# Paged decode attention: the query-key product of the sample rows, its engine and the timing of its page and query loads

A Trainium2 kernel in raw Bass, reviewed for correctness before it was run.

## The reference

~~~python
import math
import jax, jax.numpy as jnp
from jax import lax
import numpy as np
D_MODEL = 1024
BATCH = 1
SEQ = 2048
DEPTH = 1
DEC_BATCH = 8
DEC_SEQ = 1
PAST_LEN = 512
PAGE_SIZE = 128
PLE_DIM = 256
LRU_WIDTH = 512
LRU_BLOCKS = 8
LRU_BLOCK = LRU_WIDTH // LRU_BLOCKS
CONV_WIDTH = 4
ATT_HEADS = 4
ATT_HD = 64
ATT_WIDTH = ATT_HEADS * 2 * ATT_HD
MIX_WIDTH = LRU_WIDTH + ATT_WIDTH
IN_WIDTH = 2 * LRU_WIDTH + 3 * ATT_WIDTH
SPLITS = (LRU_WIDTH, 2 * LRU_WIDTH, 2 * LRU_WIDTH + ATT_WIDTH, 2 * LRU_WIDTH + 2 * ATT_WIDTH)
ROT_DIM = ATT_HD // 4
ROPE_THETA = 500000.0
Q_BLOCK = 128
D_FF = -(-8 * D_MODEL // (3 * 256)) * 256
NEG_INF = -1e30
kernel_name = 'hymba_rglru_diffattn_decode_step'
def _rmsnorm(x, g, eps=1e-6):
    xf = x.astype(jnp.float32)
    y = xf * lax.rsqrt(jnp.mean(xf * xf, axis=-1, keepdims=True) + eps)
    return (y * g.astype(jnp.float32)).astype(x.dtype)
def _rope(t, pos):
    half = ROT_DIM // 2
    inv = ROPE_THETA ** (-jnp.arange(0, ROT_DIM, 2, dtype=jnp.float32) / ROT_DIM)
    ang = pos.astype(jnp.float32)[:, None] * inv[None, :]
    cos = jnp.cos(ang)[None, :, None, :]
    sin = jnp.sin(ang)[None, :, None, :]
    tf = t.astype(jnp.float32)
    t1 = tf[..., :half]
    t2 = tf[..., half:ROT_DIM]
    out = jnp.concatenate([t1 * cos - t2 * sin, t2 * cos + t1 * sin, tf[..., ROT_DIM:]], axis=-1)
    return out.astype(t.dtype)
def _lin_combine(c1, c2):
    a1, b1 = c1
    a2, b2 = c2
    return a1 * a2, a2 * b1 + b2
def _diff_attend(q1, q2, k1, k2, v, q_pos, k_pos, lam):
    scale = ATT_HD ** -0.5
    mask = k_pos[None, :] <= q_pos[:, None]
    def probs(q, k):
        s = jnp.einsum('bqhd,bkhd->bhqk', q.astype(jnp.float32), k.astype(jnp.float32)) * scale
        return jax.nn.softmax(jnp.where(mask, s, NEG_INF), axis=-1)
    w = probs(q1, k1) - lam * probs(q2, k2)
    return jnp.einsum('bhqk,bkhe->bqhe', w, v.astype(jnp.float32))
def _attend(q1, q2, k1, k2, v, q_pos, k_pos, lam):
    b, sq = q1.shape[0], q1.shape[1]
    if sq <= Q_BLOCK or sq % Q_BLOCK != 0:
        return _diff_attend(q1, q2, k1, k2, v, q_pos, k_pos, lam)
    nb = sq // Q_BLOCK
    def split(t):
        return jnp.moveaxis(t.reshape((b, nb, Q_BLOCK) + t.shape[2:]), 1, 0)
    def one(args):
        qa, qb, qp = args
        return _diff_attend(qa, qb, k1, k2, v, qp, k_pos, lam)
    out = lax.map(one, (split(q1), split(q2), q_pos.reshape(nb, Q_BLOCK)))
    return jnp.moveaxis(out, 0, 1).reshape((b, sq) + out.shape[3:])
def _layer(x, p, conv_prev, h_prev, k_past, v_past, lw, lam_init):
    b, s, _ = x.shape
    past = 0 if k_past is None else k_past.shape[1]
    q_pos = past + jnp.arange(s, dtype=jnp.int32)
    h = _rmsnorm(x, lw['norm_pre_mix'])
    u = h @ lw['w_in']
    xl, gl, q, k, v = jnp.split(u, SPLITS, axis=-1)
    xpad = jnp.concatenate([conv_prev.astype(xl.dtype), xl], axis=1)
    xc = lw['conv_b'] + xpad[:, 0:s] * lw['conv_w'][0]
    for j in range(1, CONV_WIDTH):
        xc = xc + xpad[:, j:j + s] * lw['conv_w'][j]
    new_conv = xpad[:, -(CONV_WIDTH - 1):]
    xb = xc.reshape(b, s, LRU_BLOCKS, LRU_BLOCK)
    r = jax.nn.sigmoid(jnp.einsum('bsni,nij->bsnj', xb, lw['lru_w_a']) + lw['lru_b_a']).reshape(b, s, LRU_WIDTH)
    ig = jax.nn.sigmoid(jnp.einsum('bsni,nij->bsnj', xb, lw['lru_w_x']) + lw['lru_b_x']).reshape(b, s, LRU_WIDTH)
    log_a = -8.0 * r.astype(jnp.float32) * jax.nn.softplus(-lw['lru_L'].astype(jnp.float32))
    a = jnp.exp(log_a)
    bt = jnp.sqrt(-jnp.expm1(2.0 * log_a)) * (ig * xc).astype(jnp.float32)
    bt = bt.at[:, 0].add(a[:, 0] * h_prev.astype(jnp.float32))
    _, hs = lax.associative_scan(_lin_combine, (a, bt), axis=1)
    lru_out = hs.astype(x.dtype) * jax.nn.gelu(gl)
    new_h = hs[:, -1].astype(x.dtype)
    q = q.reshape(b, s, ATT_HEADS, 2, ATT_HD)
    k = k.reshape(b, s, ATT_HEADS, 2, ATT_HD)
    q1 = _rope(q[..., 0, :], q_pos)
    q2 = _rope(q[..., 1, :], q_pos)
    k_new = jnp.concatenate([_rope(k[..., 0, :], q_pos), _rope(k[..., 1, :], q_pos)], axis=-1)
    v_new = v.reshape(b, s, ATT_HEADS, 2 * ATT_HD)
    if k_past is None:
        k_all, v_all, k_pos = k_new, v_new, q_pos
    else:
        k_all = jnp.concatenate([k_past.astype(k_new.dtype), k_new], axis=1)
        v_all = jnp.concatenate([v_past.astype(v_new.dtype), v_new], axis=1)
        k_pos = jnp.arange(past + s, dtype=jnp.int32)
    f32 = jnp.float32
    lam = (jnp.exp(jnp.sum(lw['lambda_q1'].astype(f32) * lw['lambda_k1'].astype(f32)))
           - jnp.exp(jnp.sum(lw['lambda_q2'].astype(f32) * lw['lambda_k2'].astype(f32))) + lam_init)
    o = _attend(q1, q2, k_all[..., :ATT_HD], k_all[..., ATT_HD:], v_all, q_pos, k_pos, lam)
    o = _rmsnorm(o, lw['subln_g'], eps=1e-5) * (1.0 - lam_init)
    att_out = o.reshape(b, s, ATT_WIDTH).astype(x.dtype)
    mix = jnp.concatenate([lru_out, att_out], axis=-1) @ lw['w_out']
    x = x + _rmsnorm(mix, lw['norm_post_mix'])
    h = _rmsnorm(x, lw['norm_pre_ffn'])
    f = (jax.nn.silu(h @ lw['ffn_w_gate']) * (h @ lw['ffn_w_up'])) @ lw['ffn_w_down']
    x = x + _rmsnorm(f, lw['norm_post_ffn'])
    gate = jax.nn.sigmoid(x @ lw['ple_w_gate'])
    x = x + _rmsnorm(gate * (p @ lw['ple_w_proj']), lw['ple_norm'])
    return x, k_new, v_new, new_conv, new_h
def setup_inputs(seed: int = 0) -> dict:
    key = jax.random.key(seed)
    ks = jax.random.split(key, 40)
    f32 = jnp.float32
    n_pages = PAST_LEN // PAGE_SIZE
    n_used = DEC_BATCH * n_pages
    n_phys = n_used + max(1, n_used // 4)
    def nrm(k, shape, scale):
        return jax.random.normal(k, shape, f32) * scale
    def gain(k, shape):
        return 1.0 + 0.05 * jax.random.normal(k, shape, f32)
    page_table = jax.random.permutation(ks[0], n_phys)[:n_used].reshape(DEC_BATCH, n_pages).astype(jnp.int32)
    a0 = jax.random.uniform(ks[1], (DEPTH, LRU_WIDTH), f32, 0.9, 0.999)
    lru_L = jnp.log(a0) - jnp.log1p(-a0)
    return {
        'x_prompt': nrm(ks[2], (BATCH, SEQ, D_MODEL), 1.0),
        'x_sample': nrm(ks[3], (DEC_BATCH, DEC_SEQ, D_MODEL), 1.0),
        'cache_k': nrm(ks[4], (DEPTH, n_phys, PAGE_SIZE, ATT_HEADS, 2 * ATT_HD), 1.0),
        'cache_v': nrm(ks[5], (DEPTH, n_phys, PAGE_SIZE, ATT_HEADS, 2 * ATT_HD), 1.0),
        'state_conv': nrm(ks[6], (DEPTH, DEC_BATCH, CONV_WIDTH - 1, LRU_WIDTH), 1.0),
        'state_h': nrm(ks[7], (DEPTH, DEC_BATCH, LRU_WIDTH), 0.5),
        'page_table': page_table,
        'p_prompt': nrm(ks[8], (DEPTH, BATCH, SEQ, PLE_DIM), 1.0),
        'p_sample': nrm(ks[9], (DEPTH, DEC_BATCH, DEC_SEQ, PLE_DIM), 1.0),
        'norm_pre_mix': gain(ks[10], (DEPTH, D_MODEL)),
        'w_in': nrm(ks[11], (DEPTH, D_MODEL, IN_WIDTH), D_MODEL ** -0.5),
        'conv_w': nrm(ks[12], (DEPTH, CONV_WIDTH, LRU_WIDTH), CONV_WIDTH ** -0.5),
        'conv_b': nrm(ks[13], (DEPTH, LRU_WIDTH), 0.02),
        'lru_w_a': nrm(ks[14], (DEPTH, LRU_BLOCKS, LRU_BLOCK, LRU_BLOCK), LRU_BLOCK ** -0.5),
        'lru_b_a': nrm(ks[15], (DEPTH, LRU_BLOCKS, LRU_BLOCK), 0.02),
        'lru_w_x': nrm(ks[16], (DEPTH, LRU_BLOCKS, LRU_BLOCK, LRU_BLOCK), LRU_BLOCK ** -0.5),
        'lru_b_x': nrm(ks[17], (DEPTH, LRU_BLOCKS, LRU_BLOCK), 0.02),
        'lru_L': lru_L,
        'lambda_q1': nrm(ks[18], (DEPTH, ATT_HD), 0.1),
        'lambda_k1': nrm(ks[19], (DEPTH, ATT_HD), 0.1),
        'lambda_q2': nrm(ks[20], (DEPTH, ATT_HD), 0.1),
        'lambda_k2': nrm(ks[21], (DEPTH, ATT_HD), 0.1),
        'subln_g': gain(ks[22], (DEPTH, 2 * ATT_HD)),
        'w_out': nrm(ks[23], (DEPTH, MIX_WIDTH, D_MODEL), MIX_WIDTH ** -0.5),
        'norm_post_mix': gain(ks[24], (DEPTH, D_MODEL)),
        'norm_pre_ffn': gain(ks[25], (DEPTH, D_MODEL)),
        'ffn_w_gate': nrm(ks[26], (DEPTH, D_MODEL, D_FF), D_MODEL ** -0.5),
        'ffn_w_up': nrm(ks[27], (DEPTH, D_MODEL, D_FF), D_MODEL ** -0.5),
        'ffn_w_down': nrm(ks[28], (DEPTH, D_FF, D_MODEL), D_FF ** -0.5),
        'norm_post_ffn': gain(ks[29], (DEPTH, D_MODEL)),
        'ple_w_gate': nrm(ks[30], (DEPTH, D_MODEL, D_MODEL), D_MODEL ** -0.5),
        'ple_w_proj': nrm(ks[31], (DEPTH, PLE_DIM, D_MODEL), PLE_DIM ** -0.5),
        'ple_norm': gain(ks[32], (DEPTH, D_MODEL)),
    }
def reference(x_prompt, x_sample, cache_k, cache_v, state_conv, state_h, page_table, p_prompt, p_sample,
              norm_pre_mix, w_in, conv_w, conv_b, lru_w_a, lru_b_a, lru_w_x, lru_b_x, lru_L,
              lambda_q1, lambda_k1, lambda_q2, lambda_k2, subln_g, w_out, norm_post_mix,
              norm_pre_ffn, ffn_w_gate, ffn_w_up, ffn_w_down, norm_post_ffn,
              ple_w_gate, ple_w_proj, ple_norm):
    n_pages = page_table.shape[1]
    xp, xs = x_prompt, x_sample
    kps, vps, cps, hps, kss, vss, css, hss = [], [], [], [], [], [], [], []
    for i in range(DEPTH):
        lw = {
            'norm_pre_mix': norm_pre_mix[i], 'w_in': w_in[i], 'conv_w': conv_w[i], 'conv_b': conv_b[i],
            'lru_w_a': lru_w_a[i], 'lru_b_a': lru_b_a[i], 'lru_w_x': lru_w_x[i], 'lru_b_x': lru_b_x[i],
            'lru_L': lru_L[i], 'lambda_q1': lambda_q1[i], 'lambda_k1': lambda_k1[i],
            'lambda_q2': lambda_q2[i], 'lambda_k2': lambda_k2[i], 'subln_g': subln_g[i],
            'w_out': w_out[i], 'norm_post_mix': norm_post_mix[i], 'norm_pre_ffn': norm_pre_ffn[i],
            'ffn_w_gate': ffn_w_gate[i], 'ffn_w_up': ffn_w_up[i], 'ffn_w_down': ffn_w_down[i],
            'norm_post_ffn': norm_post_ffn[i], 'ple_w_gate': ple_w_gate[i], 'ple_w_proj': ple_w_proj[i],
            'ple_norm': ple_norm[i],
        }
        lam_init = 0.8 - 0.6 * math.exp(-0.3 * i)
        conv0 = jnp.zeros((xp.shape[0], CONV_WIDTH - 1, LRU_WIDTH), xp.dtype)
        h0 = jnp.zeros((xp.shape[0], LRU_WIDTH), jnp.float32)
        xp, kp, vp, cp, hp = _layer(xp, p_prompt[i], conv0, h0, None, None, lw, lam_init)
        db = xs.shape[0]
        k_past = cache_k[i][page_table].reshape(db, n_pages * PAGE_SIZE, ATT_HEADS, 2 * ATT_HD)
        v_past = cache_v[i][page_table].reshape(db, n_pages * PAGE_SIZE, ATT_HEADS, 2 * ATT_HD)
        xs, ksm, vsm, csm, hsm = _layer(xs, p_sample[i], state_conv[i], state_h[i], k_past, v_past, lw, lam_init)
        kps.append(kp); vps.append(vp); cps.append(cp); hps.append(hp)
        kss.append(ksm); vss.append(vsm); css.append(csm); hss.append(hsm)
    return (xp, xs, jnp.stack(kps), jnp.stack(vps), jnp.stack(cps), jnp.stack(hps),
            jnp.stack(kss), jnp.stack(vss), jnp.stack(css), jnp.stack(hss))
_drawn_inputs = setup_inputs
def setup_inputs(seed=0):
    import zlib
    import numpy as np
    out = dict(_drawn_inputs(seed))
    spreads = {}
    factors = {'lru_b_a': 8.0, 'lru_b_x': 8.0}
    for name, (base, spread) in spreads.items():
        noise = np.random.default_rng([zlib.crc32(name.encode()), seed]).standard_normal(out[name].shape)
        drawn = base * np.exp(spread * noise) if base else spread * noise
        out[name] = __import__('jax').numpy.asarray(drawn.astype(out[name].dtype))
    for name, factor in factors.items():
        out[name] = (out[name] * factor).astype(out[name].dtype)
    return out
~~~

## The kernel before

This version passed the check below.

Parts that the change does not touch are left out, as marked.

~~~python
from contextlib import ExitStack
import numpy as np
import concourse.bass as bass
from concourse import mybir
F32 = mybir.dt.float32
F32R = mybir.dt.float32r
I32 = mybir.dt.int32
ALU = mybir.AluOpType
ACT = mybir.ActivationFunctionType
AX = mybir.AxisListType.X
P = 128
D = 1024
SEQ = 2048
GROUP = 512
GROUPS = SEQ // GROUP
TILES = GROUP // P
NS = 8
WIDE = GROUP + NS
KD = D // P
LRU = 512
LC = LRU // P
TAPS = 4
HEADS = 4
HD = 64
COMP = 2 * HEADS
ROT = HD // 4
HALF = ROT // 2
PAGE = 128
PAGES = 4
FF = 2816
FB = FF // P
PLE = 256
EPS = 1e-6
EPS_SUBLN = 1e-5
LAM_INIT = 0.2
QSCALE = HD ** -0.5
PRODUCTS = ((0, 0), (0, 1), (1, 0))
# ... lines 38 to 51 left out
def project(nc, io, split, pool_turn):
    ctx = ExitStack()
    sb = lambda name, shape, dt=F32: ctx.enter_context(nc.sbuf_tensor(name, shape, dt))
    sem = lambda name: nc.alloc_semaphore(name=name)
    CH = 10
    SLOTS = 4
    RAW = 2
    AHEAD = 2
    N_CONST = 2 + LC + 4 + 4
    JOBS = 20
    FREES = 16
    Q, K, V = range(3)
    ROWS, STAGES = 4, 3
    USES = [(i, which, t) for i in range(GROUPS) for which in range(3) for t in range(TILES + (i == GROUPS - 1))]
    USE = {u: n for n, u in enumerate(USES)}
    STORED = [not (which == Q and t < TILES) for i, which, t in USES]
    ORDER = [(Q, 0), (Q, 1), (Q, 2), (Q, 3), (K, 0), (V, 0), (K, 1), (V, 1), (K, 2), (V, 2), (K, 3), (V, 3)]
# ... lines 69 to 82 left out
    with ctx:
# ... lines 84 to 126 left out
        banks = [ctx.enter_context(nc.psum_tensor(f"a_bank{n}", [P, 512], F32)) for n in range(8)]
        TB = banks[0:2]
        ACC = banks[2:6]
        SB_ = banks[6]
# ... lines 131 to 199 left out
        def _(sp):
# ... lines 201 to 207 left out
            load_x(0, 0)
            sp.dma_start(gain[:], io["norm_pre_mix"].broadcast_to([P, D])).then_inc(norm_in, 16)
            sp.dma_start(ident[:], io["ident"]).then_inc(norm_in, 16)
            load_x(0, 1)
# ... lines 212 to 254 left out
            sp.dma_start(io["h_prompt"][0, 0].rearrange("(c p) -> c p", p=P), x[0:LC, 1, LRU:LRU + P]).then_inc(small_out, 16)
        @block.gpsimd
        def _(pool):
            pool.memset(eps[:], EPS)
            pool.memset(gate_w[:], 0.0).then_inc(ready0, 1)
            for i in range(GROUPS):
                last = i == GROUPS - 1
                def store_row(which, t):
                    n = USE[i, which, t]
                    pool.wait_ge(rows_ready, n + 1)
                    pool.sem_inc(pool_turn, 1)
                    if t < TILES:
                        pool.dma_start((None, k_v, v_v)[which][i, t], rows[:, n % ROWS]).then_inc(rows_out[n % ROWS], 16)
                    else:
                        pool.dma_start(s_rows[which], rows[0:NS, n % ROWS]).then_inc(rows_out[n % ROWS], 16)
                def store_stage(which, t):
                    m = staged(i, which, t)
                    pool.wait_ge(stage_lo, m + 1)
                    pool.sem_inc(pool_turn, 1)
                    if which < V:
                        pool.dma_start(qkT_v[which][i, t], stage[:, m % STAGES].rearrange("p h a t -> p (h a) t").bitcast(F32)).then_inc(stage_out[m % STAGES], 16)
                    else:
                        pool.dma_start(v2_v[i, t], stage[:, m % STAGES].rearrange("p h a e -> p (h a e)").bitcast(F32)).then_inc(stage_out[m % STAGES], 16)
                def store_lru(g):
                    pool.wait_ge(lru_done, LC * i + g + 1)
                    pool.sem_inc(pool_turn, 1)
                    pool.dma_start(mix_v[g, :, bass.ts(i, GROUP)], lo_out[:]).then_inc(lru_out, 16)
                for g in range(3):
# ... lines 283 to 319 left out
        def _(act):
# ... lines 321 to 336 left out
            def gates(i, g):
                GB = gate_banks(i == GROUPS - 1)
# ... lines 339 to 471 left out
        def _(dve):
            V_ = nc.vector
# ... lines 474 to 540 left out
            def rotate(i, which, t):
# ... lines 542 to 549 left out
                table = rope[:, 4 * i + t] if t < TILES else rope_s[:]
                cos = table[:, 0:1, :].broadcast_to([n, COMP, HALF])
                sin = table[:, 1:2, :].broadcast_to([n, COMP, HALF])
                V_.tensor_tensor(rt[0:n, 0], t1, cos, ALU.mult)
                V_.tensor_tensor(rt[0:n, 1], t2, sin, ALU.mult)
# ... lines 555 to 567 left out
            def over(v):
                return v.rearrange("p (c o) -> p c o", o=1).broadcast_to([P, LC, NS])
            def sample_conv():
                dve.wait_ge(states_ready, 1)
# ... lines 572 to 579 left out
            def sample_lru():
                GB = gate_banks(True)
# ... lines 582 to 657 left out
        def _(pe):
# ... lines 659 to 689 left out
            def gate(i, g):
                GB = gate_banks(i == GROUPS - 1)
# ... lines 692 to 799 left out
            GB = gate_banks(True)
# ... lines 801 to 808 left out
def attend_first(nc, io, split, pool_turn, shared, early):
# ... lines 810 to 817 left out
    sem = lambda name: nc.alloc_semaphore(name=name)
    ident, ident_r, mask, nlam, gain = shared
    STEPS = [(g, h, t, kc) for g in range(1) for h in range(HEADS) for t in range(TILES) for kc in range(g + 1)]
    NSTEP = len(STEPS)
    NT, NH = 4 * HEADS, HEADS
    tile_of = [16 * g + 4 * h + t for g, h, t, kc in STEPS]
    NK = [i // 16 + 1 for i in range(NT)]
    before = [sum(NK[:i]) for i in range(NT + 1)]
    last_of = [before[i + 1] - 1 for i in range(NT)]
    RESCALED = [sum(n > 1 for n in NK[:i]) for i in range(NT + 1)]
# ... lines 828 to 833 left out
    MULT, ADD, WHI, VAL = 3, 4, 5, 6
    OUT, SQUARE, ROOT, SCALE, TURN_O = 7, 8, 9, 10, 11
    PRING, QRING, KRING, TRING = 8, 4, 4, 8
    END = NSTEP + TURN_O + 2
    FIRST = [("m", 0), ("m", 1), ("w", 0), ("w", 1)]
    with ctx:
# ... lines 840 to 863 left out
        S = [ctx.enter_context(nc.psum_tensor(f"e_S{n}", [P, 2, 512], F32)) for n in range(2)]
        WT = ctx.enter_context(nc.psum_tensor("e_WT", [P, 512], F32))
        O = ctx.enter_context(nc.psum_tensor("e_O", [P, 2, P], F32))
# ... lines 867 to 899 left out
        def _(sp):
# ... lines 901 to 930 left out
            for n, name in enumerate(("lambda_q1", "lambda_k1", "lambda_q2", "lambda_k2")):
                sp.dma_start(lam_in[:, n], io[name].broadcast_to([P, HD])).then_inc(consts_in, 16)
            sp.dma_start(gain[:], io["subln_g"].rearrange("l (e o) -> (l e) o", o=1)).then_inc(consts_in, 16)
            for i in range(1, QRING):
# ... lines 935 to 950 left out
            load_entry(3)
        @block.gpsimd
        def _(pool):
            for t in range(END):
                s = t - MULT
                if 0 <= s < NSTEP:
                    i, kc, n = tile_of[s], STEPS[s][3], size(s)
                    if kc == 0:
                        pool.wait_ge(coef_ready, i + 1)
                        pool.sem_inc(pool_turn, 1)
                    part = p[:, s % PRING, 1, 0:n]
                    nc.gpsimd.tensor_scalar(part, part, coef[:, i % TRING, 1, kc:kc + 1], 1.0, ALU.mult, ALU.mult).then_inc(t2_ready, 1)
                for h in range(NH):
                    if t == last_of[4 * h + 3] + TURN_O + 1:
                        pool.wait_ge(out_ready, h + 1)
                        pool.sem_inc(pool_turn, 1)
                        pool.dma_start(out_v[h % HEADS, :, h // HEADS * GROUP:(h // HEADS + 1) * GROUP], oT[:, h % 2]).then_inc(stored[h % 2], 16)
            for n in range(2):
                pool.wait_ge(stored[n], 16 * NH // 2)
        @block.scalar
        def _(act):
            A = nc.scalar
# ... lines 973 to 1028 left out
        def _(dve):
            V = nc.vector
# ... lines 1031 to 1039 left out
            for t in range(END):
# ... lines 1041 to 1064 left out
                if 0 <= s < NSTEP and last_of[tile_of[s]] == s:
# ... lines 1066 to 1068 left out
                    if n > 1:
# ... lines 1070 to 1073 left out
                        link(V.tensor_tensor(rl[:, 1:2], rl[:, 1:2], nlam[:], ALU.mult))
                        V.tensor_tensor(coef[:, b, :, 0:n], al[:, :, 0:n], rl[:].rearrange("p (c o) -> p c o", o=1).broadcast_to([P, 2, n]),
                                        ALU.mult).then_inc(coef_ready, 1)
                    else:
                        link(V.reciprocal(coef[:, b, :, 0:1], ls[:, b, :, 0:1]))
                        V.tensor_tensor(coef[:, b, 1, 0:1], coef[:, b, 1, 0:1], nlam[:], ALU.mult).then_inc(coef_ready, 1)
                if t < NSTEP and last_of[tile_of[t]] == t and NK[tile_of[t]] > 1:
                    i = tile_of[t]
                    b, n = i % TRING, NK[i]
                    link(V.reduce_max(top[:], m[:, b, :, 0:n], axis=AX))
                    V.tensor_tensor(dm[:, :, 0:n], m[:, b, :, 0:n], top[:].rearrange("p (c o) -> p c o", o=1).broadcast_to([P, 2, n]),
                                    ALU.subtract).then_inc(dm_ready, 1)
                for h in range(NH):
                    if t == last_of[4 * h + 3] + SCALE:
                        dve.wait_ge(std_ready, h + 1)
                        link(V.reciprocal(oss[:, h % 2], oss[:, h % 2]))
                        V.tensor_tensor(o[:, h % 2], o[:, h % 2], oss[:, h % 2].rearrange("p (t o) -> p t o", o=1).broadcast_to([P, TILES, P]), ALU.mult).then_inc(on_ready, 1)
                if NSTEP < t <= NSTEP + 4:
                    n = t - NSTEP - 1
# ... lines 1093 to 1100 left out
        def _(pe):
            T = nc.tensor
# ... lines 1103 to 1153 left out
def feed(nc, io, split, sems, pool_turn, shared, early):
    ctx = ExitStack()
    sem = lambda name: sems.enter_context(nc.semaphore(name))
    ident, ident_r, mask, nlam, sub_gain = shared
    w, raw, mixA, raw_in, split_hi, split_ready, _ = early
    CH, SLOTS, RAW, AHEAD = 84, 4, 3, 2
    PARTS = ((0, 8), (8, 16), (16, FB))
    LO = 32
    LAST = GROUPS - 1
# ... lines 1163 to 1194 left out
    GI = group_items()
    PER = len(GI)
    ALL = [(i, item) for i in range(GROUPS) for item in GI]
# ... lines 1198 to 1202 left out
    SPLITS = [[] for _ in range(len(ALL))]
    FIRST = [("m", 0, 0), ("m", 0, 1), ("w", 0), ("w", 1)]
# ... lines 1205 to 1216 left out
    ENTRIES = FIRST + [e for found in SPLITS for e in found]
    entry = {e: n for n, e in enumerate(ENTRIES)}
    STEPS = [(g, h, t, kc) for g in range(1, GROUPS) for h in range(HEADS) for t in range(TILES) for kc in range(g + 1)]
    step_no = {s: n for n, s in enumerate(STEPS)}
    NSTEP = len(STEPS)
    tile_no = lambda g, h, t: 16 * (g - 1) + 4 * h + t
    head_no = lambda g, h: 4 * (g - 1) + h
    NT, NH = 48, 12
# ... lines 1225 to 1229 left out
    LAG = lambda s: STEPS[s][0] + 1
    NTICK = NSTEP + GROUPS + 2
    PLACES = [n for n, (i, item) in enumerate(ALL) if i < LAST and item[0] in ("gate", "up", "down") and item[:2] != ("down", 2)]
    R, RH, W = NS * COMP, NS * HEADS, HEADS * P
    MULT_S = [1 + 3 * b // 2 for b in range(NS)]
    SOFT = MULT_S[-1] + 2
    VAL_S = [SOFT + 3 + 3 * b // 2 for b in range(NS)]
    FINISH = VAL_S[-1]
    PLACES = [n for n in PLACES if n > FINISH + 3]
# ... lines 1239 to 1257 left out
    UP_BANK = lambda b: 3 if b % 2 == 0 else 1
    ORDER = (2, 3, 0, 1)
    TURN = {"hnT": 0, "pT": 8, "x2T": 12}
    S_SPLIT = {"mix": 1, "hnT": 2, "f0a": 3, "f0b": 4, "f1a": 5, "f1b": 6, "p": 7, "f2a": 8, "f2b": 9, "x2T": 10}
    S_ROWS = lambda name, x=0, d=0: {"mix": 1 + d, "down": (3, 5, 8)[x] + d, "p": 7, "proj": 10 + d, "pg": 12 + d}[name]
# ... lines 1263 to 1301 left out
    with ctx:
# ... lines 1303 to 1328 left out
        PRING, TRING = 5, 4
# ... lines 1330 to 1349 left out
        top[0] = a_at + 16384
        pages = sb("d_pages", [P, 3, PAGES, W])
        qb = sb("d_q", [P, 2, W])
        sc = sb("d_scores", [P, PAGES, R])
        sel = sb("d_sel", [R, 2])
        q64 = sb("d_q64", [R, HD])
        k64 = sb("d_k64", [R, HD])
        v32 = sb("d_v32", [RH, P])
        own = sb("d_own", [R, 1])
        pp = sb("d_p", [R, PAGES * PAGE])
        st = sb("d_st", [R, 8])
        cp = sb("d_cp", [P, PAGES * R])
        wz = sb("d_wz", [P, NS, PAGES, RH])
        pair = sb("d_pair", [R, RH])
        head = sb("d_head", [RH, HEADS])
# ... lines 1365 to 1370 left out
        res = sb("d_res", [P, HEADS, NS])
        table = sb("d_table", [1, NS * PAGES], I32)
        assert top[0] - a_at <= 61440
        top[0] = a_at
# ... lines 1375 to 1385 left out
        B = [ctx.enter_context(nc.psum_tensor(f"c_bank{n}", [P, 512], F32)) for n in range(4)]
        S = ctx.enter_context(nc.psum_tensor("b_S", [P, 2, 512], F32))
        WT = ctx.enter_context(nc.psum_tensor("b_WT", [P, 512], F32))
        O = ctx.enter_context(nc.psum_tensor("b_O", [P, 2, 2, P], F32))
        OT, PT = S[:, 0], S[:, 1]
        ST, SO = WT, O[:].rearrange("p a b e -> p (a b e)")
# ... lines 1392 to 1438 left out
        small_in = sem("d_small_in")
        pages_in = [sem(f"d_pages_in{n}") for n in range(3)]
        qb_in = [sem(f"d_q_in{n}") for n in range(2)]
        prod_ready = sem("d_products")
        prod_used = sem("d_products_summed")
        to_act = sem("d_to_act")
# ... lines 1445 to 1490 left out
        GAINS = ("norm_post_mix", "norm_pre_ffn", "norm_post_ffn", "ple_norm")
# ... lines 1492 to 1531 left out
        PLAIN = [n for n, (i, item) in enumerate(ALL) if item[0] == "mix1" or (item[0] == "mix0" and item[1] < 3) or
# ... lines 1533 to 1543 left out
        def _(sp):
# ... lines 1545 to 1556 left out
            def load_gain(n):
                sp.dma_start(gains[:, n % 2], io[GAINS[n]].broadcast_to([P, D])).then_inc(gain_in[n % 2], 16)
            def load_row(view, i, t):
                sp.dma_start(xr[:, t % 2], view[i, t]).then_inc(xr_in[t % 2], 16)
            def load_p(i, t):
                sp.dma_start(pin[:, t % 2], p_v[i, t]).then_inc(p_in[t % 2], 16)
# ... lines 1563 to 1574 left out
            def load_pages(n):
                cache, b = caches[n // NS], n % NS
                if n >= 3:
                    if n - 3 < NS:
                        sp.wait_ge(prod_used, n - 2)
                    else:
                        sp.wait_ge(vs_done, n - 2 - NS)
                for j in range(PAGES):
                    page = sp.value_load(table[0:1, b * PAGES + j:b * PAGES + j + 1], min_val=0, max_val=cache.shape[0] - 1)
                    sp.dma_start(pages[:, n % 3, j], cache[page]).then_inc(pages_in[n % 3], 16)
            def load_qb(b):
                if b >= 2:
                    sp.wait_ge(prod_ready, b - 1)
                sp.dma_start(qb[:, b % 2], srows[0][b:b + 1].broadcast_to([P, W])).then_inc(qb_in[b % 2], 16)
            def load_q(i):
                g, h, t = i // 16 + 1, i // 4 % 4, i % 4
# ... lines 1591 to 1609 left out
            sp.dma_start(v32[:], srows[2].rearrange("b (h e) -> (b h) e", e=P)).then_inc(small_in, 16)
            for n in range(4):
                load_k(n)
            for n, (i, item) in enumerate(ALL):
                if item == ("mix0", 1):
                    wait_if_any(sp, x2_ready, TILES * i)
                    for t in range(2):
                        load_row(x_v, i, t)
                    if i == LAST:
                        sp.wait_ge(stored, 16 * NH)
                        sp.dma_start(s_xr[:], x_s).then_inc(s_in, 16)
                        sp.dma_start(s_pin[:], p_s).then_inc(s_in, 16)
                if item == ("mix1", 0) and i:
                    sp.wait_ge(y_ready, TILES * i)
                    load_gain(1)
                if item == ("mix1t", 3):
                    sp.wait_ge(x1_ready, nth(i, 0))
                    load_row(x_v, i, 2)
                if item == ("near", 0):
                    sp.wait_ge(x1_ready, nth(i, 1))
                    load_row(x_v, i, 3)
                if item == ("gate", 2):
                    sp.wait_ge(hn_ready, TILES * i + len(tiles(i)))
                    for k in (2, 3):
                        load_gain(k)
                if item == ("gate", 10):
                    for t in range(2):
                        load_p(i, t)
                    sp.wait_ge(x1_out, 16 * (TILES * i + TILES))
                    for t in range(2):
                        load_row(x1_v, i, t)
                if item in (("gate", 18), ("gate", 19)):
                    t = item[1] - 16
                    bank, count = job[i, "pT", t - 2]
                    sp.wait_ge(acc_done[bank], count)
                    load_p(i, t)
                if item in (("downt", 3), ("proj", 0)):
                    t = 2 if item[0] == "downt" else 3
                    sp.wait_ge(x2_ready, nth(i, t - 2))
                    load_row(x1_v, i, t)
                if item == ("pg", 0, 3) and i < LAST:
                    sp.wait_ge(x2_ready, TILES * i + TILES)
                    load_gain(0)
                if n:
                    for x in range(4, NT):
                        if item_of_score[last_step[x - 4]] == n - 1:
                            load_q(x)
                    for x in range(4, len(kv)):
                        if item_of_score[last_use[x - 4]] == n - 1:
                            load_k(x)
                        if item_of_value[last_use[x - 4]] == n - 1:
                            load_v(x)
                if n + 2 < len(ALL):
                    for e in SPLITS[n + 2]:
                        load_entry(e)
                for b in range(NS):
                    if n == MULT_S[b]:
                        if b + 2 < NS:
                            load_qb(b + 2)
                        load_pages(b + 2)
                    if n == VAL_S[b] and b + 2 + NS < 2 * NS:
                        load_pages(b + 2 + NS)
                if n == FINISH + 1:
                    sp.wait_ge(vs_done, NS)
                    for x in range(4):
                        load_q(x)
                        load_v(x)
                if n == FINISH + 3:
                    sp.wait_ge(res_ready, 1)
                    for h in range(HEADS):
                        sp.dma_start(io["mixT"][LRU + h * P:LRU + h * P + P, SEQ:SEQ + NS], res[:, h]).then_inc(res_out, 16)
                if (i, item) == (1, ("gate", 1)):
                    sp.wait_ge(res_out, 16 * HEADS)
                    sp.dma_start(s_mix[:], mix_v[:, :, SEQ:]).then_inc(s_in, 16)
        @block.gpsimd
        def _(pool):
            for n, (i, item) in enumerate(ALL):
                for b in range(NS):
                    if n == MULT_S[b]:
                        pool.wait_ge(pages_in[b % 3], 16 * PAGES * (b // 3 + 1))
                        pool.wait_ge(qb_in[b % 2], 16 * (b // 2 + 1))
                        pool.sem_inc(pool_turn, 1)
                        view = pages[:, b % 3]
                        nc.gpsimd.tensor_tensor(view, view, qb[:, b % 2:b % 2 + 1].broadcast_to([P, PAGES, W]), ALU.mult).then_inc(prod_ready, 1)
                s = valued(n)
                if s is not None:
                    g, h, t, kc = STEPS[s]
                    x = tile_no(g, h, t)
                    if kc == 0:
                        pool.wait_ge(coef_ready, x + 1)
                        pool.sem_inc(pool_turn, 1)
                    part = p[:, s % PRING, 1, 0:size(s)]
                    nc.gpsimd.tensor_scalar(part, part, coef[:, x % TRING, 1, kc:kc + 1], 1.0, ALU.mult, ALU.mult).then_inc(t2_ready, 1)
                x = finished(n, 2)
                if x is not None and x % 4 == 3:
                    pool.wait_ge(out_ready, x // 4 + 1)
                    pool.sem_inc(pool_turn, 1)
                    pool.dma_start(out_v[x // 4 % 4, :, (x // 16 + 1) * GROUP:(x // 16 + 2) * GROUP], oT[:]).then_inc(stored, 16)
                if item == ("gate", 1):
                    for t in range(TILES):
                        pool.wait_ge(x1_ready, nth(i, t))
                        pool.sem_inc(pool_turn, 1)
                        pool.dma_start(x1_v[i, t], rows[:, t]).then_inc(x1_out, 16)
                if i and item in (("mix0", 1), ("mix0", 2)):
                    for t in (2 * item[1] - 2, 2 * item[1] - 1):
                        pool.wait_ge(y_ready, TILES * (i - 1) + t + 1)
                        pool.sem_inc(pool_turn, 1)
                        pool.dma_start(y_v[i - 1, t], rows[:, t]).then_inc(y_out, 16)
            for t in turns(LAST, TILES, 0, 1, 2, 3):
                pool.wait_ge(y_ready, nth(LAST, t))
                pool.sem_inc(pool_turn, 1)
                pool.dma_start(y_v[LAST, t] if t < TILES else y_s, frow(t)).then_inc(y_out, 16)
            pool.wait_ge(y_out, 16 * (TILES * GROUPS + 1))
        @block.scalar
        def _(act):
            A = nc.scalar
            link = Chain(act, act_chain)
            def split_first(e):
                n = entry[e]
                act.wait_ge(raw_in[n % RAW], 16 * (n // RAW + 1))
                if e[0] == "w":
                    if e[1] >= SLOTS:
                        wait_used(act, e[1] - SLOTS)
                    A.activation(w[:, e[1] % SLOTS, 0], raw[:, n % RAW], ACT.Copy).then_inc(split_hi, 1)
                else:
                    if e[1]:
                        for t in range(2, TILES) if e[2] < 2 else range(TILES):
                            wait_done(act, e[1] - 1, "proj" if e[2] < 2 else "pg", 1, t)
                    A.activation(operands(e[1], e[2])[:, :, 0], raw[:, n % RAW].rearrange("p (k n) -> p k n", k=2), ACT.Copy).then_inc(split_hi, 1)
            def copy_out(i, key, dst):
                wait_done(act, i, *key)
                bank = job[(i, *key)][0]
                A.activation(dst, B[bank][:], ACT.Copy).then_inc(acc_free[bank], 1)
            def copy_half(i, d, t):
                if t < TILES:
                    wait_if_any(act, y_out, 16 * TILES * i if d == 0 else 0)
                    copy_out(i, ("mix", d, t), rows[:, t, d * 512:d * 512 + 512])
            def norm(k, t, src):
                n = size_of(t)
                link(A.activation(junk[0:n], src[0:n], ACT.Square, accum_out=ss[0:n, k, t:t + 1]))
# ... lines 1750 to 1777 left out
            for n, (i, item) in enumerate(ALL):
# ... lines 1779 to 1900 left out
                if n == SOFT + 2:
                    act.wait_ge(from_pe, 2)
                    A.activation(cp[:], PT[:, 0:PAGES * R], ACT.Copy).then_inc(from_act, 1)
                if n == FINISH + 1:
                    act.wait_ge(to_act, 2)
# ... lines 1906 to 1923 left out
        def _(dve):
            V = nc.vector
# ... lines 1926 to 2012 left out
            for n, (i, item) in enumerate(ALL):
# ... lines 2014 to 2096 left out
                        dve.wait_ge(st_lo, S_SPLIT["p"])
                        V.nop().then_inc(so_free, 1)
                s = scored(n)
                if s is not None:
                    g, h, t, kc = STEPS[s]
                    x = tile_no(g, h, t)
                    dve.wait_ge(s_done, s + 1)
                    link(V.reduce_max(m[:, x % TRING, :, kc], S[:, :, 0:size(s)], axis=AX))
                    V.tensor_scalar(nm[:, x % TRING, :, kc], m[:, x % TRING, :, kc], -QSCALE, None, ALU.mult).then_inc(nm_ready, 1)
                s = valued(n)
                if s is not None:
                    g, h, t, kc = STEPS[s]
                    x, c = tile_no(g, h, t), size(s)
                    dve.wait_ge(t2_ready, s + 1)
                    V.scalar_tensor_tensor(p[:, s % PRING, 0, 0:c], p[:, s % PRING, 0, 0:c], coef[:, x % TRING, 0, kc:kc + 1],
                                           p[:, s % PRING, 1, 0:c], ALU.mult, ALU.add).then_inc(wc_ready, 1)
                s = scored(n)
                if s is not None and STEPS[s][3] == STEPS[s][0]:
                    g, h, t, kc = STEPS[s]
                    x = tile_no(g, h, t)
                    link(V.reduce_max(row_top[:], m[:, x % TRING, :, 0:g + 1], axis=AX))
                    V.tensor_tensor(dm[:, :, 0:g + 1], m[:, x % TRING, :, 0:g + 1], row_top[:].rearrange("p (c o) -> p c o", o=1).broadcast_to([P, 2, g + 1]),
                                    ALU.subtract).then_inc(dm_ready, 1)
                s = valued(n)
                if s is not None:
                    dve.wait_ge(wt_hi, s + 1)
                    V.tensor_tensor(wT[:, 1, 0:size(s)], WT[:, 0:size(s)], wT[:, 0, 0:size(s)].bitcast(F32), ALU.subtract).then_inc(wt_lo, 1)
                if was[0] in ("up", "far"):
                    b = was[1]
                    dve.wait_ge(f_hi, FB * j + b + 1)
                    V.tensor_tensor(fT[:, b % 8, 1], act1[:, b % 2], fT[:, b % 8, 0].bitcast(F32), ALU.subtract).then_inc(f_lo, 1)
                x = finished(n, 1)
                if x is not None:
                    dve.wait_ge(ob_ready, x + 1)
                    if x >= 4:
                        dve.wait_ge(o_turned, x // 4)
                    V.tensor_tensor(o[:, x % 4], O[:, 0, 0], ob[:], ALU.add).then_inc(o_ready, 1)
                s = scored(n)
                if s is not None and STEPS[s][3] == STEPS[s][0]:
                    g, h, t, kc = STEPS[s]
                    y, c = tile_no(g, h, t), g + 1
                    b = y % TRING
                    dve.wait_ge(exp_done, 2 * s + 2)
                    dve.wait_ge(al_ready, y + 1)
                    link(V.tensor_tensor(la[:, :, 0:c], ls[:, b, :, 0:c], al[:, :, 0:c], ALU.mult))
                    link(V.reduce_sum(rl[:], la[:, :, 0:c], axis=AX))
                    link(V.reciprocal(rl[:], rl[:]))
                    link(V.tensor_tensor(rl[:, 1:2], rl[:, 1:2], nlam[:], ALU.mult))
                    V.tensor_tensor(coef[:, b, :, 0:c], al[:, :, 0:c], rl[:].rearrange("p (c o) -> p c o", o=1).broadcast_to([P, 2, c]),
                                    ALU.mult).then_inc(coef_ready, 1)
                if x is not None and x % 4 == 3:
                    dve.wait_ge(ostd_ready, x // 4 + 1)
                    link(V.reciprocal(oss[:], oss[:]))
                    V.tensor_tensor(o[:], o[:], oss[:].rearrange("p (t o) -> p t o", o=1).broadcast_to([P, TILES, P]), ALU.mult).then_inc(on_ready, 1)
                for b in range(NS):
                    if n == MULT_S[b] + 1:
                        dve.wait_ge(prod_ready, b + 1)
                        V.reduce_sum(sc[:, :, b * COMP:(b + 1) * COMP], pages[:, b % 3].rearrange("p n (c d) -> p n c d", d=HD), axis=AX).then_inc(prod_used, 1)
                if n == SOFT - 1:
                    dve.wait_ge(small_in, 16 * 4)
                    link(V.scalar_tensor_tensor(st[:, 5:6], sel[:, 1:2], nlam[0:R], sel[:, 0:1], ALU.mult, ALU.add))
                    link(V.tensor_tensor(q64[:], q64[:], k64[:], ALU.mult))
                    link(V.reduce_sum(own[:], q64[:], axis=AX))
                if n == SOFT:
                    dve.wait_ge(from_pe, 1)
                    link(V.reduce_max(st[:, 0:1], OT[0:R], axis=AX))
                    link(V.tensor_tensor(st[:, 0:1], st[:, 0:1], own[:], ALU.max))
                    V.tensor_scalar(st[:, 1:2], st[:, 0:1], -QSCALE, None, ALU.mult).then_inc(to_act, 1)
                if n == SOFT + 1:
                    dve.wait_ge(from_act, 1)
                    link(V.tensor_tensor(st[:, 4:5], st[:, 2:3], st[:, 3:4], ALU.add))
                    link(V.reciprocal(st[:, 4:5], st[:, 4:5]))
                    link(V.tensor_tensor(st[:, 4:5], st[:, 4:5], st[:, 5:6], ALU.mult))
                    V.tensor_scalar(pp[:], pp[:], st[:, 4:5], None, ALU.mult)
                    V.tensor_tensor(st[:, 6:7], st[:, 3:4], st[:, 4:5], ALU.mult).then_inc(to_pe, 1)
                if n == SOFT + 2:
                    dve.wait_ge(from_act, 2)
                    c4 = cp[:].rearrange("p (n r c) -> p n r c", n=PAGES, c=2)
                    for b in range(NS):
                        r = slice(b * HEADS, (b + 1) * HEADS)
                        ins = V.tensor_tensor(wz[:, b, :, r], c4[:, :, r, 0], c4[:, :, r, 1], ALU.add)
                    ins.then_inc(to_pe, 1)
                    link(V.tensor_copy(wo[:], PT[0:RH, 2 * P:2 * P + 1]))
                if n == FINISH:
                    dve.wait_ge(vs_done, NS)
                    link(V.tensor_tensor(mine[:], OT[0:RH].rearrange("p (h e) -> p h e", h=HEADS),
                                         head[:].rearrange("p (h o) -> p h o", o=1).broadcast_to([RH, HEADS, P]), ALU.mult))
                    link(V.reduce_sum(os_[:], mine[:].rearrange("p h e -> p e h"), axis=AX))
                    link(V.scalar_tensor_tensor(os_[:], v32[:], wo[:], os_[:], ALU.mult, ALU.add))
                    link(V.tensor_tensor(osq[:], os_[:], os_[:], ALU.mult))
                    V.reduce_sum(d_ss[:], osq[:], axis=AX).then_inc(to_act, 1)
                if n == FINISH + 1:
                    dve.wait_ge(from_act, 3)
                    link(V.reciprocal(ors[:], ors[:]))
                    V.tensor_scalar(os_[:], os_[:], ors[:], None, ALU.mult).then_inc(to_pe, 1)
                if n == FINISH + 2:
                    dve.wait_ge(from_pe, 3)
                    V.tensor_scalar(res[:].rearrange("p h b -> p b h"), PT[:, 0:RH].rearrange("p (b h) -> p b h", h=HEADS), sub_gain[:], None, ALU.mult).then_inc(res_ready, 1)
                if last and kind == "down" and item[2] == 0 and item[3] < 2:
                    b0, b1 = PARTS[item[1]]
                    if item[3] == 0:
                        s_lo(f"f{item[1]}a", s_fT[:, b0:b1 - 1], ST[:, 0:(b1 - 1 - b0) * NS])
                    else:
                        s_lo(f"f{item[1]}b", s_fT[:, b1 - 1:b1], ST[:, (b1 - 1 - b0) * NS:(b1 - b0) * NS])
                if i and item in (("mix0", 0), ("mix0", 1)):
                    for t in (2 * item[1], 2 * item[1] + 1):
                        finish(i - 1, t)
            for t in turns(LAST, TILES, 0, 1, 2, 3):
                gated(LAST, 1, t)
            for t in turns(LAST, TILES, 0, 1, 2, 3):
                finish(LAST, t)
        @block.tensor
        def _(pe):
            T = nc.tensor
# ... lines 2211 to 2425 left out
            for n, (i, item) in enumerate(ALL):
# ... lines 2427 to 2434 left out
                if n == SOFT:
                    pe.wait_ge(prod_used, NS)
                    for j in range(PAGES):
                        ins = T.transpose(OT[0:R, j * PAGE:(j + 1) * PAGE], sc[:, j], ident[:])
                    ins.then_inc(from_pe, 1)
                if n == SOFT + 2:
                    pe.wait_ge(to_pe, 1)
                    for j in range(PAGES):
                        T.transpose(PT[:, j * R:(j + 1) * R], pp[:, j * PAGE:(j + 1) * PAGE], ident[0:R, 0:R])
                    T.matmul(PT[0:RH, 2 * P:2 * P + 1], pair[:], st[:, 6:7], start=True, stop=True).then_inc(from_pe, 1)
                for b in range(NS):
                    if n == VAL_S[b]:
                        if b == 0:
                            pe.wait_ge(to_pe, 2)
                        pe.wait_ge(pages_in[(NS + b) % 3], 16 * PAGES * ((NS + b) // 3 + 1))
                        for j in range(PAGES):
                            ins = T.matmul(OT[0:RH], wz[:, b, j], pages[:, (NS + b) % 3, j], start=b == 0 and j == 0, stop=b == NS - 1 and j == PAGES - 1)
                        ins.then_inc(vs_done, 1)
                if n == FINISH + 2:
# ... lines 2454 to 2500 left out
def build(nc, io):
    with ExitStack() as sems:
        pool_turn = sems.enter_context(nc.semaphore("pool_turn"))
        split = {name: nc.dram_tensor(f"split_{name}", shape, F32, kind="Internal").ap()
                 for name, shape in (("qT", (HEADS, 2, 2, HD, SEQ)), ("kT", (HEADS, 2, 2, HD, SEQ)), ("v2", (SEQ, HEADS, 2, P)))}
        with nc.cleanup_on_exit():
            project(nc, io, split, pool_turn)
        with nc.sbuf_tensor("ident", [P, P], F32) as ident, nc.sbuf_tensor("ident_r", [P, P], F32R) as ident_r, \
                nc.sbuf_tensor("mask_r", [P, P], F32R) as mask, nc.sbuf_tensor("nlam", [P, 1], F32) as nlam, \
                nc.sbuf_tensor("sub_gain", [P, 1], F32) as sub_gain:
# ... lines 2511 to 2515 left out
            raw_in = [sems.enter_context(nc.semaphore(f"c_raw_in{n}")) for n in range(3)]
            split_hi, split_ready = (sems.enter_context(nc.semaphore(name)) for name in ("c_split_hi", "c_split_ready"))
            early = (w, raw, mixA, raw_in, split_hi, split_ready, base + 108 * 1024)
            with nc.cleanup_on_exit():
                attend_first(nc, io, split, pool_turn, shared, early)
            feed(nc, io, split, sems, pool_turn, shared, early)
_INS = ["x_prompt", "x_sample", "cache_k", "cache_v", "state_conv", "state_h", "page_table", "p_prompt", "p_sample",
        "norm_pre_mix", "w_in", "conv_w", "conv_b", "lru_w_a", "lru_b_a", "lru_w_x", "lru_b_x", "lru_L",
# ... lines 2524 to 2526 left out
_OUTS = [("y_prompt", (1, SEQ, D)), ("y_sample", (NS, 1, D)),
# ... lines 2528 to 2531 left out
_SCRATCH = [("q", (SEQ + NS, LRU)), ("mixT", (D, SEQ + NS)), ("x1", (SEQ + NS, D))]
def _constants():
    inv = np.float32(500000.0) ** (-np.arange(0, ROT, 2, dtype=np.float32) / np.float32(ROT))
    positions = np.concatenate([np.arange(SEQ), np.full(NS, PAGES * PAGE)]).astype(np.float32)
    angle = positions[:, None] * inv[None, :]
    key, query = np.arange(P)[None, :], np.arange(P)[:, None]
    return {
# ... lines 2539 to 2541 left out
        "sel": np.tile(np.eye(2, dtype=np.float32), (NS * HEADS, 1)),
    }
def kernel(**inputs):
# ... lines 2545 to 2548 left out
    for name, a in [(n, inputs[n]) for n in _INS] + list(_constants().items()):
        a = np.ascontiguousarray(a)
        arrays[f"in_{name}"] = a
        io[name] = nc.dram_tensor(f"in_{name}", a.shape, mybir.dt.from_np(a.dtype), kind="ExternalInput").ap()
    for name, shape in _OUTS:
        io[name] = nc.dram_tensor(f"out_{name}", shape, F32, kind="ExternalOutput").ap()
    for name, shape in _SCRATCH:
        io[name] = nc.dram_tensor(f"scratch_{name}", shape, F32, kind="Internal").ap()
# ... lines 2557 to 2560 left out
~~~

## The change

The element-wise product of each sample's cached key pages with its query row moves from GpSimd to the Vector engine, directly in front of the per-head sum that consumes it. GpSimd is left with the prompt attention's scaling and its store DMAs. The loads of the sample two ahead are issued one item later, so that SP waits for the product in the item where the Vector engine now makes it.

~~~diff
--- before.py
+++ after.py
@@ -1662,9 +1662,9 @@
                 if n + 2 < len(ALL):
                     for e in SPLITS[n + 2]:
                         load_entry(e)
                 for b in range(NS):
-                    if n == MULT_S[b]:
+                    if n == MULT_S[b] + 1:
                         if b + 2 < NS:
                             load_qb(b + 2)
                         load_pages(b + 2)
                     if n == VAL_S[b] and b + 2 + NS < 2 * NS:
@@ -1683,15 +1683,8 @@
                     sp.dma_start(s_mix[:], mix_v[:, :, SEQ:]).then_inc(s_in, 16)
         @block.gpsimd
         def _(pool):
             for n, (i, item) in enumerate(ALL):
-                for b in range(NS):
-                    if n == MULT_S[b]:
-                        pool.wait_ge(pages_in[b % 3], 16 * PAGES * (b // 3 + 1))
-                        pool.wait_ge(qb_in[b % 2], 16 * (b // 2 + 1))
-                        pool.sem_inc(pool_turn, 1)
-                        view = pages[:, b % 3]
-                        nc.gpsimd.tensor_tensor(view, view, qb[:, b % 2:b % 2 + 1].broadcast_to([P, PAGES, W]), ALU.mult).then_inc(prod_ready, 1)
                 s = valued(n)
                 if s is not None:
                     g, h, t, kc = STEPS[s]
                     x = tile_no(g, h, t)
@@ -2149,8 +2142,12 @@
                     link(V.reciprocal(oss[:], oss[:]))
                     V.tensor_tensor(o[:], o[:], oss[:].rearrange("p (t o) -> p t o", o=1).broadcast_to([P, TILES, P]), ALU.mult).then_inc(on_ready, 1)
                 for b in range(NS):
                     if n == MULT_S[b] + 1:
+                        dve.wait_ge(pages_in[b % 3], 16 * PAGES * (b // 3 + 1))
+                        dve.wait_ge(qb_in[b % 2], 16 * (b // 2 + 1))
+                        view = pages[:, b % 3]
+                        V.tensor_tensor(view, view, qb[:, b % 2:b % 2 + 1].broadcast_to([P, PAGES, W]), ALU.mult).then_inc(prod_ready, 1)
                         dve.wait_ge(prod_ready, b + 1)
                         V.reduce_sum(sc[:, :, b * COMP:(b + 1) * COMP], pages[:, b % 3].rearrange("p n (c d) -> p n c d", d=HD), axis=AX).then_inc(prod_used, 1)
                 if n == SOFT - 1:
                     dve.wait_ge(small_in, 16 * 4)
~~~

## The check

The check is the build for the chip, then a run in the instruction-level simulator with its race detector on. The run must end, and the outputs must be finite and agree with the reference within bounds. The ways it can end:

A. it passes
B. a data race: two accesses to the same memory (SBUF, PSUM or DRAM) that nothing orders, a PSUM bank conflict among them
C. a semaphore race: a wait that different increments can meet, or an increment or clear that is not ordered with a wait and can change what the wait sees
D. deadlock or hang: instructions wait on each other for ever, whether the build finds the cycle, the simulator stops, or the run times out
E. NaN or inf turns up in an output or on the way
F. wrong values: finite, but they differ from the reference by more than the check allows
G. a read of memory that was never written or still holds another tile's data, or an access out of bounds
H. the build refuses the kernel: no space, an operand or instruction that the hardware rules do not allow, or a check of the builder such as low-precision accumulation
I. the chip stops the program with an error

## The review, before the run

**Schedule.** `MULT_S` is 1, 2, 4, 5, 7, 8, 10, 11, so product and sum for b = 0..7 run on Vector at items 2, 3, 5, 6, 8, 9, 11, 12. `SOFT` is 13, where PE waits for `prod_used` 8. The last sum at item 12 is in time.

**Deadlock, the largest risk.** SP now waits at item `MULT_S[b] + 1`.
- `load_qb(b + 2)` needs `prod_ready >= b + 1` for b = 0..5. That makes SP items 2, 3, 5, 6, 8, 9 wait on Vector in the same item.
- The old code already had SP wait on Vector in the same item at 2, 5, 8 and 11. For example, `load_pages(3)` at SP item 2 needed `prod_used >= 1`, raised at Vector item 2. The new same-item waits are 3, 6 and 9.
- Each would hang only if Vector, before its product in item n, needed something SP issues later. In SP's order the weight entries (`SPLITS[n + 2]`) and the row loads of `("mix1t", 3)` and `("near", 0)` come before the page loads of their item. Weights run two items ahead.
- In the other direction, sample b's pages are issued at SP item `MULT_S[b-2] + 1`, three items before Vector needs them. An SP wait would have to depend on Vector work three items ahead to close a cycle. The visible ones (`x1_ready`, `hn_ready`) concern work that PE itself needs about then.
- `load_pages(8)` at item 11 needs `prod_used >= 6`, raised at Vector item 9. `load_pages(9)` at item 12 needs 7, raised at item 11. `load_pages(10)` at item 16 needs 8, raised at item 12.

**`pages`, three slots.** The DMA writes the slot, Vector multiplies in place, Vector sums, and the next DMA writes.
- DMA to product: `dve.wait_ge(pages_in[b % 3], 16 * PAGES * (b // 3 + 1))` asks for 64, 128 or 192, which is all four DMAs of each fill.
- Product to sum on one engine: the Trainium skill (VectorE page) says that program order alone does not make a same-engine read after write safe. The retained `dve.wait_ge(prod_ready, b + 1)` closes this.
- Sum to next fill: `sp.wait_ge(prod_used, n - 2)`. The sum follows the product, so both accesses are covered.
- Value pages 11 and later wait on `vs_done`, unchanged.

**`qb`, two slots.** The product waits for `qb_in[b % 2]` at 16 per use. A refill waits for the product that read the slot, so neither semaphore receives a new increment while an older wait is pending.

**Semaphore counts.** `prod_ready` still rises eight times, now from one in-order engine. `prod_used` is unchanged. Eight `pool_turn` increments disappear. Every shown use of `pool_turn` is a `sem_inc` and no shown line waits for its value.

**Reused memory.** The later rings overlay the page area. `load_q` and `load_v` come after `vs_done >= NS`. PE raises that only after waiting for `prod_used >= NS`, which follows all products and their reads of `qb`. GpSimd no longer touches this area, which removes an accessor.

**Other GpSimd work.** Each store and each tile's first `tensor_scalar` keeps its own wait (`coef_ready`, `out_ready`, `x1_ready`, `y_ready`). None relied on the removed waits. The attention steps sit after `FINISH + 3` = 29.

**Operands.** Input and output are [128, 4, 512] fp32. The query operand has a zero step over the page dimension, a form that Vector instructions here already use. Both inputs start at partition 0, so the different-quadrant hang does not apply. Input and output patterns are identical, so the in-place form is element by element. `b`, `view`, `W` and `PAGES` resolve in the Vector block as they did in the GpSimd block.

**Numerics.** It is the same fp32 product feeding the same fp32 sum, and nothing is read before its DMA lands.

**Least trust.** The same-item waits at SP items 3, 6 and 9 deserve the least, because part of Vector's earlier work in those items is not shown. The matching waits at 2, 5, 8 and 11 passed before, and SP's weight and page loads run ahead of Vector.

Chances: A 0.91, B 0.02, C 0.01, D 0.03, E 0.005, F 0.01, G 0.005, H 0.01, I 0.00.

Forecast: A

## The result

The version passed the check. It also gave the right result on a Trainium2 chip.

## An earlier try

An earlier version of this change deadlocked:

~~~text
DeadlockException: Deadlock detected!
simulate(): machine quiescent with 12 timeline(s) still parked — deadlock:
  core 0 I-13063: parked on SemWait { wait: SyncWait { sync_type: semaphore, id: 115, ant_name: Some("c_xr_in0"), wait_mode: sem_ge_imm, wait_value: Some(32), wait_reg: None }, receive_overhead_ns: 7 }
  core 0 I-13065: parked on DeviceAcquire { device: Engine { engine: DVE, component: WAIT_STAGE }, role: OTHER, parts: DeviceParts { mask: 65535, mode: 0 } }
  core 0 I-13067: parked on DeviceAcquire { device: Engine { engine: DVE, component: WAIT_STAGE }, role: OTHER, parts: DeviceParts { mask: 65535, mode: 0 } }
  core 0 I-17832: parked on SemWait { wait: SyncWait { sync_type: semaphore, id: 130, ant_name: Some("c_hn_ready"), wait_mode: sem_ge_imm, wait_value: Some(2), wait_reg: None }, receive_overhead_ns: 12 }
  core 0 I-7133: parked on SemWait { wait: SyncWait { sync_type: semaphore, id: 180, ant_name: Some("d_products"), wait_mode: sem_ge_imm, wait_value: Some(5), wait_reg: None }, receive_overhead_ns: 0 }
[cut]
~~~

From that version to this one:

~~~diff
--- before.py
+++ after.py
@@ -1657,19 +1657,19 @@
                     for x in range(4, len(kv)):
                         if item_of_score[last_use[x - 4]] == n - 1:
                             load_k(x)
                         if item_of_value[last_use[x - 4]] == n - 1:
                             load_v(x)
                 if n + 2 < len(ALL):
                     for e in SPLITS[n + 2]:
                         load_entry(e)
                 for b in range(NS):
-                    if n == MULT_S[b]:
+                    if n == MULT_S[b] + 1:
                         if b + 2 < NS:
                             load_qb(b + 2)
                         load_pages(b + 2)
                     if n == VAL_S[b] and b + 2 + NS < 2 * NS:
                         load_pages(b + 2 + NS)
                 if n == FINISH + 1:
                     sp.wait_ge(vs_done, NS)
                     for x in range(4):
                         load_q(x)
~~~

## Which parts matter

Each of these was run through the same check:

- the change without its part at lines 1666 to 1666 (from `if n == MULT_S[b]:`) of the kernel before: deadlocked ("DeadlockException: Deadlock detected! / simulate(): machine quiescent with 12 timeline(s) still parked — deadlock: /   core 0 I-13063: parked on SemWait { wait: SyncWait { sync_type: semaphore, id: 115, ant_name: Some("c_xr_in0"), wait_mode: sem_ge_imm, wait_value: Some(32), wait_reg: None }, receive_overhead_ns: 7 }")
- the change without its part at lines 1687 to 1693 (from `for b in range(NS):`) of the kernel before: failed with a data race ("RaceCondition: Single-core race (core 0) / READ(d_pages_6710) without proper synchronization with prior op WRITE(d_pages_6710) which is Pool instruction #127, but this READ is only synchronized with Pool instructions through #126. / Prior Instruction I-8809 :  PL TensorTensor out=[dt.float32@d_pages_6710_set:[[6144, 128], [1, 2048]]] in=[dt.float32@d_pages_6710_set:[[6144, 128], [1, 2048]], dt.float32@d_q_6711_set:[[1024, 128], [0, 4], [1, 512]]] op=AluOpType.mult  update:S[d_products]++1")
- the change without its part at lines 2153 to 2153 (from `dve.wait_ge(prod_ready, b + 1)`) of the kernel before: deadlocked ("DeadlockException: Deadlock detected! / simulate(): machine quiescent with 48 timeline(s) still parked — deadlock: /   core 0 I-13008: parked on SemWait { wait: SyncWait { sync_type: semaphore, id: 180, ant_name: Some("d_products"), wait_mode: sem_ge_imm, wait_value: Some(1), wait_reg: None }, receive_overhead_ns: 7 }")

## Why

**Where SP waits, decided by the earlier try.** SP's page block holds two waits on the products. `load_qb(b + 2)` runs `sp.wait_ge(prod_ready, b - 1)`, which asks for the product of sample b. `load_pages(b + 2)` runs `sp.wait_ge(prod_used, n - 2)`, which asks for the sum of sample b - 1.

The earlier try kept `if n == MULT_S[b]:` on SP while Vector multiplied at `MULT_S[b] + 1`. It stopped with one instruction on `d_products` >= 5 and another on `c_xr_in0` >= 32, with the DVE wait stage occupied behind it. On SP the value 5 is `load_qb(6)`, called for b = 4 at item `MULT_S[4]` = 7.

Vector makes that product at item 8, and earlier in its order stands the wait on `xr_in[0]`. By the printed calls, the second load of that slot in group 0 is `load_row(x_v, i, 2)` under `("mix1t", 3)`. SP reaches that line only after item 7. So SP waited at item 7 for Vector, and Vector, before the product, waited for a load that SP had not yet issued.

The version that passed tests `n == MULT_S[b] + 1`, so SP asks for the fifth product at item 8. The two outcomes together place `("mix1t", 3)` at item 8. Any earlier, and the load would have been issued before SP stopped in the failing run. Any later, and this version would hang in the same way.

Inside the item, the row loads stand above the page block, so the row is requested first. Moving the page block above the row loads would bring the cycle back; that is not run. Restoring only the old SP line, in the run with that part left out, gives the same first line of deadlock.

**One producer.** With the GpSimd block left in place beside the new Vector block, the race detector reported a READ of `d_pages` not synchronised with Pool's `TensorTensor` write. Both engines then multiply in place, and the waits printed in front of Vector's product are on `pages_in` and `qb_in`, not on GpSimd's product. The message does not name the reading instruction. Both producers also raise `prod_ready`, so its count would no longer mean one product per sample.

**No producer.** Without the inserted Vector lines, nothing raises `prod_ready`. A wait for `d_products` >= 1 parks for ever, and the retained `dve.wait_ge(prod_ready, b + 1)` asks for exactly that at b = 0. That run removed the product, not the wait.

**Product to sum.** Both are now on Vector. The Trainium skill's VectorE page says that a same-engine read after write is not safe by program order alone. The retained wait, on the increment that the product itself carries, orders the two. Deleting only that wait is not run.

**Slots.** The product waits for all four page DMAs with `16 * PAGES * (b // 3 + 1)`: 64, 128 or 192. A page slot is refilled after the sum of the sample it held, and a query slot after the product that read it. Value pages 8 to 10 fall under the same `prod_used` rule, and 11 and later wait for the unchanged `vs_done`.

**Not settled.** Vector's code between its item start and the product is partly left out, as is the item list. The identity of the `xr` load and item 8 are worked out from the printed calls and the two outcomes. The printed message does not name the engines of the `d_products` and `c_xr_in0` waiters; SP and Vector are inferred from the instruction ids and the parked DVE entries. The role of the `c_hn_ready` waiter in the deadlock is not shown.

## On a chip

This version also gave the right result on a Trainium2 chip, so correctness there does not rest on the simulator pass alone. What stays open is other timings: the Trainium skill's VectorE page says that a same-engine read after write can return stale data without a semaphore, and here the wait on `prod_ready` covers it in the code.

## The review in hindsight

The forecast was right, and the step that decided it is the one the earlier try bears out. The review put the hang as "only if Vector, before its product in item n, needed something SP issues later", and noted that the row loads of `("mix1t", 3)` "come before the page loads of their item". That is the very load on which the earlier try locked up.

Its second support was also sound. The old SP code at item 8 already waited through `load_pages(7)` for `prod_used` >= 5, raised by Vector at item 8, so the tightest item had passed before. Its least-trusted places were the new same-item waits at 3, 6 and 9, which the passing run closes.

One argument is narrow: "An SP wait would have to depend on Vector work three items ahead to close a cycle" counts the distance of the page loads, and for those it holds. The cycle of the earlier try ran through a row load, and one item of difference was enough. The review's first test, what Vector needs before the product, is the one that covers the row loads.

## What to carry to other kernels

When work moves to another engine, redo the wait order for every queue that waits on it, and ask what the new engine must receive before it reaches that work. If the waiting queue issues one of those inputs later in its own order, the two lock up, even when earlier trips of the same loop went through. Remove the old producer with the move, and keep a semaphore between producer and consumer even when both now sit on one Vector queue.
